# A change to a kernel

A Trainium2 kernel in raw Bass. Each change is traced through the code before it is run; then its result is given, and at the end why.

## The inputs

From the reference program:

~~~python
D_MODEL = 1024
BATCH = 1
SEQ = 512
DEPTH = 1
CHUNK = 64
HEAD_DIM = 64
RWKV_HEADS = 8
D_RWKV = RWKV_HEADS * HEAD_DIM
DECAY_LORA = 64
ICLR_LORA = 64
DECAY_SCALE = 0.606531
GN_EPS = 64e-5
ATT_HEADS = 8
D_ATT = ATT_HEADS * HEAD_DIM
IDX_HEADS = 8
IDX_DIM = 64
TOPK_MAX = 256
Q_BLOCK = 128
NORM_EPS = 1e-6
N_RWKV_COLS = 3 * D_RWKV + DECAY_LORA + ICLR_LORA + D_RWKV
N_DSA_COLS = 3 * D_ATT + D_ATT + IDX_HEADS * IDX_DIM + IDX_DIM + IDX_HEADS
N_MERGE_COLS = 2 * D_MODEL
N_IN = N_RWKV_COLS + N_DSA_COLS + N_MERGE_COLS
RWKV_SPLITS = (D_RWKV, 2 * D_RWKV, 3 * D_RWKV, 3 * D_RWKV + DECAY_LORA,
               3 * D_RWKV + DECAY_LORA + ICLR_LORA)
DSA_SPLITS = (D_ATT, 2 * D_ATT, 3 * D_ATT, 4 * D_ATT,
              4 * D_ATT + IDX_HEADS * IDX_DIM,
              4 * D_ATT + IDX_HEADS * IDX_DIM + IDX_DIM)
_first_inputs = first_inputs
_narrow_inputs = first_inputs
GRID_W = 64
CTX_LEN = 256
D_MIX = D_MODEL
CONV_CH = D_MIX // 2
CONV_WIDTH = 31
def setup_inputs(seed=0):
    out = dict(first_inputs(seed))
    for name, value in second_inputs(seed + 1).items():
        if name != "x":
            out[name + "_2"] = value
    for name, value in third_inputs(seed + 2).items():
        if name != "x":
            out[name + "_3"] = value
    return out
def setup_inputs(seed=0):
    import zlib
    import numpy as np
    out = dict(_drawn_inputs(seed))
    spreads = {}
    factors = {'q_gain': 5.89,
     'k_gain': 7.6,
     'b_mod_2': 2.92,
     'norm_mix_g_2': 8.0,
     'conv_b_2': 7.84,
     'conv_ln_g_2': 8.0,
     'conv_ln_b_2': 8.0,
     'rpb_2': 8.0,
     'norm_ffn_g_2': 6.184}
    for name, (base, spread) in spreads.items():
        noise = np.random.default_rng([zlib.crc32(name.encode()), seed]).standard_normal(out[name].shape)
        drawn = base * np.exp(spread * noise) if base else spread * noise
        out[name] = jnp.asarray(drawn.astype(out[name].dtype))
    for name, factor in factors.items():
        out[name] = (out[name] * factor).astype(out[name].dtype)
    return out
~~~

## The kernel

This version passes the check below. Parts that the changes do not touch are left out, as marked.

~~~python
from contextlib import ExitStack
import numpy as np
import concourse.bass as bass
from concourse import mybir
F32 = mybir.dt.float32
ALU = mybir.AluOpType
ACT = mybir.ActivationFunctionType
AXX = mybir.AxisListType.X
MUL, ADD, SUB, MAX, MIN = ALU.mult, ALU.add, ALU.subtract, ALU.max, ALU.min
P = 128
T = 512
D = 1024
KD = D // P
TB = T // P
L = 256
HD = 64
BIG = 1e30
BANKS = 8
# ... lines 19 to 21 left out
E_ = 16
CAP = 64
# ... lines 24 to 26 left out
        self.sem, self.total, self.base = sem, 0, 0
# ... lines 28 to 30 left out
    def at(self, n):
        return self.base + n
# ... lines 33 to 35 left out
    def __call__(self, ins, sig=None, step=1):
# ... lines 37 to 40 left out
    def after(self, sig, n):
        self.eng.wait_ge(sig.sem, sig.at(n))
# ... lines 43 to 70 left out
class Chip:
# ... lines 72 to 75 left out
        self.xT = sb("xT", [P, KD, T])
# ... lines 77 to 82 left out
        self.mod2 = sb("mod2", [P, 48, 2])
        self.sm = sb("small", [P, 192])
        self.eps = sb("eps", [P, 4])
        self.ps = ctx.enter_context(nc.psum_tensor("ps", [P, BANKS, 512], F32))
# ... lines 87 to 100 left out
    def v(self, name, i=0, n=None):
        a, w = AT[name]
        return self.vec[:, a + i:a + i + (n or 1)]
    def m(self, name):
        i = MASKS.index(name)
        return self.msk[:, i * P:(i + 1) * P]
    def m4(self, name):
        return self.m(name).unsqueeze(1).to_broadcast([P, 4, P])
    def slot(self, i, n=1, kt=None):
        a = self.W[:, i:i + n, :].rearrange("p s n -> p (s n)")
        return a.rearrange("p (k t) -> p k t", t=T)
# ... lines 112 to 128 left out
    def block_view(self, i):
        _, kt, c = self.plan[i]
        return self.ring[:, i % RING, 0:kt * c].rearrange("p (k c) -> p k c", k=kt)
    def block_wait(self, eng, i):
        eng.wait_ge(*self.arrived[i])
# ... lines 134 to 147 left out
def project(ch, nblocks, tiles, ahead=RING, extra_sync=None, vector_after=None, scalar_after=None):
    nc = ch.nc
    first = ch.used
    R = BANKS
# ... lines 152 to 164 left out
    for n, t in enumerate(tiles):
        ch.free_at[first + t[0]] = (ready.sem, ready.at(n + 1))
    with nc.Block() as block:
# ... lines 168 to 173 left out
        def _(pe):
            last = -1
            for n, t in enumerate(tiles):
                b, kind, where, src, ntok, ev = t
                i = first + b
                if b != last:
                    ch.block_wait(pe, i)
# ... lines 181 to 189 left out
                bank = ch.ps[:, n % R, :]
# ... lines 191 to 228 left out
    ch.used = first + nblocks
# ... lines 230 to 233 left out
def normalise(ch, src, dst, ntok, gain, shift, width=D):
# ... lines 235 to 318 left out
def block1_rwkv_projection(ch):
# ... lines 320 to 322 left out
    for b, (dst, first) in enumerate(outs):
        for j in range(1 if first == 12 else 4):
# ... lines 325 to 329 left out
            def part_v(v, dve, ps, sig, t8=t8, mu=mu, o=dst[:, j, :]):
                v(dve.tensor_copy(o[:, 0:1], t8[:, 0:1]))
                v(dve.scalar_tensor_tensor(o[:, 1:T], ps[:, 0:T - 1], mu, t8[:, 1:T], MUL, ADD), sig)
            tiles.append((b, "T", j * P, ch.hT, T, (part_a, part_v)))
    project(ch, 5, tiles, ahead=0)
def rwkv_prepare(ch):
# ... lines 336 to 346 left out
    ps = ch.ps
    with nc.Block() as block:
# ... lines 349 to 354 left out
        def _(dve):
# ... lines 356 to 363 left out
            for j in range(4):
                v(dve.tensor_tensor_scan(t4[:, j, :], keep, t2[:, j, :], 0.0, MUL, ADD), cum_ready)
# ... lines 366 to 371 left out
            for j in range(4):
                v(dve.tensor_scalar(t3[:, j, :], t3[:, j, :], 1.0, ch.v("k_a", j), SUB, MUL))
                v(dve.scalar_tensor_tensor(t3[:, j, :], t3[:, j, :], 1.0, kT[:, j, :], ADD, MUL))
# ... lines 375 to 423 left out
def rwkv_transpose(ch):
    nc, ps = ch.nc, ch.ps
    pairs = [(ch.slot(6), ch.slot(9)), (ch.slot(7), ch.slot(10)), (ch.slot(2), ch.slot(11)),
             (ch.slot(4), ch.rslot(7))]
    turned, copied = ch.counters("turned", "turned_copied")
    with nc.Block() as block:
        @block.tensor
        def _(pe):
            for n in range(16):
# ... lines 433 to 435 left out
                for j in range(4):
                    ins = pe.transpose(ps[:, n % 4, j * P:(j + 1) * P], src[:, j, (n % 4) * P:(n % 4 + 1) * P],
                                       ch.m("ident"))
                ins.then_inc(turned.sem, 1)
                turned.total += 1
        @block.scalar
        def _(act):
            a = Line(act, ch.S["scalar_step"])
            for n in range(16):
                a.after(turned, n + 1)
                a(act.copy(pairs[n // 4][1][:, n % 4, :], ps[:, n % 4, :]), copied)
def rwkv_within_chunks(ch):
    nc, ps = ch.nc, ch.ps
# ... lines 449 to 454 left out
    I4 = ch.m4("ident")
    products, evacuated = ch.counters("chunk_products", "chunk_evacuated")
    def head(half, b):
        h = 4 * half + b
        return h, slice(64 * (h % 2), 64 * (h % 2) + 64), h // 2
    def tok(s):
        return slice(s * P, (s + 1) * P)
    def steps(half):
        def gram(left, right):
            def f(b, s):
                h, rows, j = head(half, b)
                return left[rows, j, tok(s)], right[rows, j, tok(s)]
# ... lines 467 to 474 left out
        return [
            (gram(nT, bT), "mask", [(d, "mL16")]), (gram(bT, nT), "mask", [(xd, "mU16"), (xo, "mUoff")]),
            (gram(kdT, nT), "mask", [(lk, "mU")]),
            (mm(xd, d), "copy", d2), (mm(d, xd), "copy", xd2),
            (mm(d2, inv), "add", (inv, inv)),
            (mm(xd2, d2), "copy", d), (mm(d2, xd2), "copy", xd),
            (mm(d, inv), "add", (inv, inv)),
            (mm(xd, d), "copy", d2), (mm(d2, inv), "add", (inv, inv)),
            ("turn", "copy", xd2), (mm(xo, xd2), "copy", d2),
            (mm(d2, inv), "add", (d, inv)), (mm(d2, d), "add", (d, inv)), (mm(d2, d), "add", (d, inv)),
            (value(lk), "value", xd), ("w2", "w2", None), ("w1", "w1", None),
        ]
    with nc.Block() as block:
        @block.tensor
        def _(pe):
            n = 0
            for half in range(2):
                for left_right, how, _ in steps(half):
                    for b in range(4):
                        if n >= 4:
                            pe.wait_ge(evacuated.sem, evacuated.at(n - 3))
                        h, rows, j = head(half, b)
                        bank = ps[:, n % BANKS, :]
                        for s in range(4):
                            if left_right == "turn":
                                ins = pe.transpose(bank[:, tok(s)], inv[:, b, s, :], ch.m("ident"))
                            elif left_right == "w2":
                                ins = pe.matmul(bank[:, s * HD:(s + 1) * HD], d[:, b, s, :], xd[:, b, s, 0:HD],
                                                start=True, stop=True)
                            elif left_right == "w1":
                                ins = pe.matmul(bank[rows, tok(s)], nN[:, s, h * HD:(h + 1) * HD],
                                                d[:, b, s, :], start=True, stop=True)
                            else:
                                left, right = left_right(b, s)
                                ins = pe.matmul(bank[:, s * right.shape[-1]:(s + 1) * right.shape[-1]],
# ... lines 510 to 514 left out
        def _(dve):
            v = Line(dve, ch.S["vector_step"])
            n = 0
            for half in range(2):
                for left_right, how, out in steps(half):
                    for b in range(4):
                        h, rows, j = head(half, b)
                        v.after(products, n + 1)
                        flat = ps[:, n % BANKS, :]
                        bank = flat.rearrange("p (s t) -> p s t", t=P)
                        if how == "mask":
                            if len(out) == 2:
                                v(dve.tensor_tensor(out[0][0][:, b], bank, ch.m4(out[0][1]), MUL))
                                v(dve.tensor_tensor(inv[:, b], out[0][0][:, b], I4, ADD))
                            v(dve.tensor_tensor(out[-1][0][:, b], bank, ch.m4(out[-1][1]), MUL), evacuated)
                        elif how == "copy":
                            v(dve.tensor_copy(out[:, b], bank), evacuated)
                        elif how == "add":
                            v(dve.tensor_tensor(out[0][:, b], bank, out[1][:, b], ADD), evacuated)
                        elif how == "value":
                            v(dve.tensor_copy(xd[:, b, :, 0:HD], flat[:, 0:4 * HD].rearrange("p (s t) -> p s t", t=HD)),
                              evacuated)
                        elif how == "w2":
                            v(dve.tensor_copy(w2[:, :, h * HD:(h + 1) * HD],
                                              flat[:, 0:4 * HD].rearrange("p (s t) -> p s t", t=HD)), evacuated)
                        elif how == "w1":
                            v(dve.tensor_copy(w1T[rows, j, :], flat[rows, :]), evacuated)
                        n += 1
def rwkv_chain(ch):
    nc, ps = ch.nc, ch.ps
# ... lines 545 to 552 left out
    with nc.Block() as block:
        @block.tensor
        def _(pe):
            for c in range(7):
                s, rows = c // 2, slice(64 * (c % 2), 64 * (c % 2) + 64)
                if c > 0:
                    pe.wait_ge(s_ready.sem, s_ready.at(c + 1))
                    for j in range(4):
                        ins = pe.matmul(ps[rows, 0, j * P:(j + 1) * P], w1T[:, j, c * 64:(c + 1) * 64],
# ... lines 562 to 565 left out
                for j in range(4):
                    cols = slice(j * P, (j + 1) * P)
                    pe.matmul(ps[:, 1, cols], kN[rows, s, cols], vN[rows, s, cols], start=True, stop=False)
                    ins = pe.matmul(ps[:, 1, cols], bN[rows, s, cols], u[rows, s, cols], start=False, stop=True)
# ... lines 570 to 578 left out
        def _(dve):
            v = Line(dve, ch.S["vector_step"])
            v(dve.memset(states[0], 0.0), s_ready)
            for c in range(8):
                s, rows = c // 2, slice(64 * (c % 2), 64 * (c % 2) + 64)
                if c > 0:
                    v.after(u_sum, c)
                    v(dve.tensor_tensor(u[rows, s, :], ps[rows, 0, :], u[rows, s, :], ADD), u_ready)
                if c < 7:
                    v.after(s_sum, c + 1)
                    v(dve.tensor_tensor(tmp, ps[:, 1, :].rearrange("p (j t) -> p j t", t=P), bd, MUL))
                    v(dve.tensor_tensor(tmp, tmp, states[c], ADD))
                    v(dve.tensor_tensor(states[c + 1], tmp, end[:, :, c:c + 1].to_broadcast([P, 4, P]), MUL),
                      s_ready)
def rwkv_output(ch):
    nc, ps = ch.nc, ch.ps
# ... lines 595 to 603 left out
    with nc.Block() as block:
        @block.tensor
        def _(pe):
            for j in range(4):
                for e in range(2):
                    rows = slice(64 * e, 64 * e + 64)
                    for i, key in enumerate((bT, kdT)):
# ... lines 611 to 615 left out
                        for s in range(4):
                            cols = slice(s * P, (s + 1) * P)
                            ins = pe.matmul(ps[:, 2 * e + i, cols], key[rows, j, cols], rdT[rows, j, cols],
# ... lines 619 to 624 left out
                bank = 4 + j % 2
                for c in range(8):
                    pe.matmul(ps[:, bank, c * 64:(c + 1) * 64], states[c][:, j, :], rdT[:, j, c * 64:(c + 1) * 64],
                              start=c == 0, stop=False, skip_group_check=True)
                for e in range(2):
                    rows, hc = slice(64 * e, 64 * e + 64), slice((2 * j + e) * HD, (2 * j + e + 1) * HD)
                    for s in range(4):
                        cols = slice(s * P, (s + 1) * P)
                        pe.matmul(ps[rows, bank, cols], u[:, s, hc], mb[2 * e][:, s, :], start=False, stop=False,
                                  skip_group_check=True)
                        ins = pe.matmul(ps[rows, bank, cols], vN[:, s, hc], mb[2 * e + 1][:, s, :],
# ... lines 636 to 649 left out
        def _(dve):
# ... lines 651 to 657 left out
            for j in range(4):
                v.after(sums, j + 1)
                v(dve.scalar_tensor_tensor(cen[:, j, :], ps[:, j, :], -1.0 / HD, yT[:, j, :], MUL, ADD), cen_out)
# ... lines 661 to 663 left out
            for j in range(4):
                v(dve.tensor_scalar(cen[:, j, :], cen[:, j, :], ch.v("gn_w", j), ch.v("gn_b", j), MUL, ADD))
            v(dve.tensor_tensor(cen, cen, bonus, ADD))
# ... lines 667 to 669 left out
        def _(act):
            a = Line(act, ch.S["scalar_step"])
            for j in range(4):
                a.after(y_sum, j + 1)
                a(act.copy(yT[:, j, :], ps[:, 4 + j % 2, :]), y_out)
# ... lines 675 to 681 left out
def head_norm(ch, tiles, mask, width, eps_col=0):
    nc, ps = ch.nc, ch.ps
# ... lines 684 to 718 left out
def attention(ch, units, scale, sinks=False, sync_body=None):
    nc, ps = ch.nc, ch.ps
# ... lines 721 to 724 left out
    scores, softened, taken_max, expd, normed, turned, copied, summed, taken = ch.counters(
# ... lines 726 to 732 left out
    with nc.Block() as block:
# ... lines 734 to 738 left out
        def _(pe):
            for i in range(N + 3):
                if i < N:
# ... lines 742 to 744 left out
                    for k, c0 in u["keys"]:
                        n = k.shape[-1] if len(k.shape) == 2 else k.shape[-1] * k.shape[-2]
                        bank, off = 2 * (i % 2) + c0 // 512, c0 % 512
                        ins = pe.matmul(ps[:, bank, off:off + n], u["q"], k, start=True, stop=True)
                    ins.then_inc(scores.sem, 1)
                    scores.total += 1
                if 2 <= i < N + 2:
# ... lines 752 to 755 left out
                    for t in range(u["cols"] // P):
                        ins = pe.transpose(ps[:, 4 + t // 4, (t % 4) * P:(t % 4 + 1) * P],
                                           S[(i - 2) % 3][:, t * P:(t + 1) * P], ch.m("ident"))
                    ins.then_inc(turned.sem, 1)
                    turned.total += 1
                if i >= 3:
# ... lines 762 to 766 left out
                    for t, val in enumerate(vs):
                        ins = pe.matmul(ps[u["rows"], 6 + gi % 2, u["col"]:u["col"] + P], val,
# ... lines 769 to 772 left out
        def _(dve):
            v = Line(dve, ch.S["vector_step"])
            for i in range(N + 5):
                if i < N:
# ... lines 777 to 779 left out
                    if i >= 3:
                        v.after(turned, i - 2)
# ... lines 782 to 784 left out
                    for n, (b, c0, w) in enumerate(u["biases"]):
                        v(dve.scalar_tensor_tensor(s[:, c0:c0 + w], both[:, c0:c0 + w], scale, b, MUL, ADD),
# ... lines 787 to 795 left out
                if 1 <= i < N + 1:
                    u, stat = units[i - 1], st[:, (i - 1) % 4, :]
                    v.after(expd, i)
                    if sinks:
                        v(dve.tensor_tensor(stat[:, 2:3], stat[:, 2:3], stat[:, 4:5], ADD))
# ... lines 801 to 807 left out
        def _(act):
            a = Line(act, ch.S["scalar_step"])
            for i in range(N + 2):
# ... lines 811 to 816 left out
                if i >= 2:
                    u = units[i - 2]
                    a.after(turned, i - 1)
# ... lines 820 to 822 left out
                    a(act.copy(pT[(i - 2) % 2][:, 0:u["cols"]], both[:, 0:u["cols"]]), copied)
# ... lines 824 to 838 left out
def dsa_scores(ch):
    nc, ps = ch.nc, ch.ps
# ... lines 841 to 843 left out
    dots, relus, added = ch.counters("index_dots", "index_relus", "index_added")
    units = [(s, h) for s in range(1, 4) for h in range(8)]
    with nc.Block() as block:
        @block.tensor
        def _(pe):
            for i, (s, h) in enumerate(units):
                if i >= 4:
                    pe.wait_ge(relus.sem, relus.at(i - 3))
                rows, n = slice(64 * (h % 2), 64 * (h % 2) + 64), P * (s + 1)
                pe.matmul(ps[:, i % 4, 0:n], iq[rows, h // 2, s * P:(s + 1) * P], ik[rows, 0, 0:n],
# ... lines 854 to 856 left out
        def _(act):
            a = Line(act, ch.S["scalar_step"])
            for i, (s, h) in enumerate(units):
                a.after(dots, i + 1)
                if i >= 4:
                    a.after(added, i - 3)
# ... lines 863 to 865 left out
        def _(dve):
            v = Line(dve, ch.S["vector_step"])
            for i, (s, h) in enumerate(units):
# ... lines 869 to 871 left out
                if h == 0:
                    v(dve.tensor_scalar(score[:, s, 0:n], rel[:, i % 4, 0:n], w, None, MUL), added)
                else:
                    v(dve.scalar_tensor_tensor(score[:, s, 0:n], rel[:, i % 4, 0:n], w, score[:, s, 0:n], MUL, ADD),
                      added)
def dsa_select(ch):
    score, bias = ch.slot(8), ch.slot(7)
    best = ch.sm[:, 152:160]
    def run(v, dve):
        v(dve.tensor_copy(bias[:, 0, 0:P], ch.m("adm")))
        for s in range(1, 4):
            n = P * (s + 1)
            row = score[:, s, 0:n]
            v(dve.tensor_tensor(row[:, n - P:n], row[:, n - P:n], ch.m("adm"), ADD))
# ... lines 886 to 890 left out
def dsa_attention(ch):
    q, k, v, gate, bias, out = (ch.slot(0), ch.slot(1), ch.slot(3), ch.slot(4), ch.slot(7), ch.slot(11))
    units = []
    for h in range(8):
        rows, j = slice(64 * (h % 2), 64 * (h % 2) + 64), h // 2
        for s in range(4):
# ... lines 897 to 899 left out
            units.append(dict(
                q=q[rows, j, s * P:(s + 1) * P], keys=[(k[rows, j, 0:n], 0)],
                biases=[(bias[:, s, 0:n], 0, n)], plain=[], cols=n,
                values=[v[:, t, h * HD:(h + 1) * HD] for t in range(s + 1)],
                rows=rows, col=s * P, close=close if h % 2 == 1 and s == 3 else None))
    attention(ch, units, HD ** -0.5)
def block1(ch):
# ... lines 907 to 911 left out
    normalise(ch, ch.xT, ch.hT, T, gain, shift)
# ... lines 913 to 934 left out
    for b in range(2):
        for j in range(4):
            def part(v, dve, ps, sig, n=4 * b + j):
                v(dve.tensor_tensor(tmp[:, n % 4, :], ps, gb[:, n, :], MUL), sig)
                v(dve.tensor_tensor(merged[:, n, :], merged[:, n, :], tmp[:, n % 4, :], ADD))
# ... lines 940 to 942 left out
    for b in range(2):
        for j in range(4):
            def part(v, dve, ps, sig, n=4 * b + j):
                v(dve.scalar_tensor_tensor(ch.xT[:, n, :], ps, ch.mod1[:, 16 + n:17 + n], ch.xT[:, n, :], MUL, ADD), sig)
# ... lines 947 to 955 left out
def block2_modulation(ch):
    src = ch.sm[:, 8:24].rearrange("p (k c) -> p k c", c=2)
    tiles = [modulation_tile(ch, b, src, 2, ch.mod2[:, 4 * b:4 * b + 4, :], ch.v("b_mod_2", 4 * b, 4))
             for b in range(12)]
    project(ch, 12, tiles)
def block2_gains(ch):
    with ch.nc.Block() as block:
        @block.vector
        def _(dve):
            v = Line(dve, ch.S["vector_step"])
            for o, j, c, g in ((24, 8, 0, "norm_mix_g_2"), (32, 8, 1, "norm_mix_g_2"), (40, 32, 0, "norm_ffn_g_2")):
                v(dve.scalar_tensor_tensor(ch.sm[:, o:o + 8], ch.mod2[:, j:j + 8, c], 1.0, ch.v(g, 0, 8), ADD, MUL))
def conv_taps(ch, vpad, y):
    def run(v, dve):
        for j in range(4):
            for w in range(31):
                src, tap = vpad[:, j, w:w + T], ch.v("conv_w_2", 4 * w + j)
                if w == 0:
                    v(dve.tensor_scalar(y[:, j, :], src, tap, ch.v("conv_b_2", j), MUL, ADD))
                else:
                    v(dve.scalar_tensor_tensor(y[:, j, :], src, tap, y[:, j, :], MUL, ADD))
    return run
def conv_norm(ch, y):
    nc, ps = ch.nc, ch.ps
# ... lines 980 to 1015 left out
def neighbourhood_attention(ch):
# ... lines 1017 to 1030 left out
    for h in range(8):
        rows, j = slice(64 * (h % 2), 64 * (h % 2) + 64), h // 2
        def prepare(line, dve, h=h):
            line.after(loaded, 16 * (h + 1))
            t = tab[h % 2].rearrange("p (r c) -> p r c", c=64)
            line(dve.tensor_tensor(t, t, ch.m("win")[:, 0:64].unsqueeze(1).to_broadcast([P, 14, 64]), ADD))
        for s in range(4):
            def close(line, dve, ps, sig, j=j):
                line(dve.tensor_copy(out[:, j, :], ps), sig)
            units.append(dict(
                q=q[rows, j, s * P:(s + 1) * P], keys=[(k[rows, j, 0:512], 0), (k[rows, j, 512:768], 512)],
                biases=[(tab[h % 2][:, (6 - 2 * s) * 64:(6 - 2 * s) * 64 + 512], 0, 512)], plain=[(512, 256)],
                cols=768, values=[v[:, t, h * HD:(h + 1) * HD] for t in range(6)],
                rows=rows, col=s * P, close=close if h % 2 == 1 and s == 3 else None,
                prepare=prepare if s == 0 else None))
    attention(ch, units, HD ** -0.5, sync_body=load)
def block2_mixer(ch):
# ... lines 1048 to 1056 left out
    normalise(ch, ctxT, hcT, L, [ch.sm[:, 32 + i:33 + i] for i in range(8)], [ch.mod2[:, i, 1:2] for i in range(8)])
    normalise(ch, ch.xT, ch.hT, T, [ch.sm[:, 24 + i:25 + i] for i in range(8)], [ch.mod2[:, i, 0:1] for i in range(8)])
# ... lines 1059 to 1069 left out
        def part_a(a, act, ps, sig, j=j):
            a(act.activation(sig_g[:, j, :], ps, ACT.Sigmoid), sig)
        def part_v(v_, dve, ps, sig, j=j):
# ... lines 1073 to 1079 left out
    project(ch, 5, tiles, vector_after=conv_taps(ch, vpad, y))
# ... lines 1081 to 1083 left out
    for b in range(2):
        for j in range(4):
            def part(v_, dve, ps, sig, n=4 * b + j):
                v_(dve.scalar_tensor_tensor(ch.xT[:, n, :], ps, ch.mod2[:, 16 + n, 0:1], ch.xT[:, n, :], MUL, ADD), sig)
            tiles.append((b, "T", j * P, ch.slot(7, 2), T, (None, part)))
    project(ch, 2, tiles)
def route(ch):
    nc, ps = ch.nc, ch.ps
    wr = ch.slot(2).rearrange("p a t -> p (a t)")[:, 0:128].rearrange("p (k e) -> p k e", e=E_)
    hN = ch.slot(0, 2).rearrange("p a t -> p (a t)").rearrange("p (s d) -> p s d", d=D)
    aff, place = (ch.slot(3)[:, i, 0:64].rearrange("p (s e) -> p s e", e=E_) for i in (0, 1))
    row, sel, pos = (ch.slot(4)[0:E_, i, :] for i in (0, 1, 2))
    best = ch.sm[0:E_, 152:160]
    st = ch.sm[:, 96:104].rearrange("p (i s) -> p i s", s=4)
    aux, turned, copied, steps, expd = ch.counters("aux_loaded", "route_turned", "route_copied", "route_steps",
                                                  "route_exp")
    with nc.Block() as block:
# ... lines 1101 to 1105 left out
        def _(pe):
            pe.wait_ge(aux.sem, aux.at(16))
            for s in range(4):
                for k in range(KD):
                    ins = pe.matmul(ps[:, 0, s * E_:(s + 1) * E_], ch.hT[:, k, s * P:(s + 1) * P], wr[:, k, :],
                                    start=k == 0, stop=k == KD - 1)
            ins.then_inc(turned.sem, 1)
            for n in range(8):
                if n >= 4:
                    pe.wait_ge(copied.sem, copied.at(n - 3))
                for j in range(4):
                    k, s = 4 * (n % 2) + j, n // 2
                    ins = pe.transpose(ps[:, 1 + n % 4, j * P:(j + 1) * P], ch.hT[:, k, s * P:(s + 1) * P], ch.m("ident"))
                ins.then_inc(turned.sem, 1)
            pe.wait_ge(steps.sem, steps.at(1))
            for s in range(4):
                ins = pe.transpose(ps[0:E_, 5, s * P:(s + 1) * P], aff[:, s, :], ch.m("ident"))
            ins.then_inc(turned.sem, 1)
            pe.wait_ge(steps.sem, steps.at(2))
            for s in range(4):
                ins = pe.transpose(ps[:, 6, s * E_:(s + 1) * E_], pos[:, s * P:(s + 1) * P], ch.m("ident")[0:E_, 0:E_])
            ins.then_inc(turned.sem, 1)
            turned.total += 11
        @block.scalar
        def _(act):
            a = Line(act, ch.S["scalar_step"])
            a.after(expd, 1)
            a(act.activation(aff, aff, ACT.Exp), expd)
            for n in range(8):
                a.after(turned, n + 2)
                a(act.copy(hN[:, n // 2, (n % 2) * 512:(n % 2 + 1) * 512], ps[:, 1 + n % 4, :]), copied)
        @block.vector
        def _(dve):
            v = Line(dve, ch.S["vector_step"])
            v.after(turned, 1)
            logits = ps[:, 0, 0:64].rearrange("p (s e) -> p s e", e=E_)
            wide = st[:, 0, :].unsqueeze(2).to_broadcast([P, 4, E_])
            v(dve.tensor_reduce(st[:, 0, :], logits, AXX, MAX))
            v(dve.tensor_tensor(aff, logits, wide, SUB), expd)
            v.after(expd, 2)
            v(dve.tensor_reduce(st[:, 0, :], aff, AXX, ADD))
            v(dve.reciprocal(st[:, 0, :], st[:, 0, :]))
            v(dve.tensor_tensor(aff, aff, wide, MUL), steps)
            v.after(turned, 10)
            v(dve.tensor_copy(row, ps[0:E_, 5, :]))
            for _ in range(CAP // 8):
                v(dve.max(best, row))
                v(dve.match_replace(row, best, row, -1.0))
            v(dve.tensor_scalar(sel, row, 0.0, None, ALU.is_lt))
            v(dve.tensor_tensor_scan(pos, ch.eps[0:E_, 3:4].to_broadcast([E_, T]), sel, 0.0, MUL, ADD))
            v(dve.tensor_tensor(pos, pos, sel, MUL), steps)
            v.after(turned, 11)
            v(dve.tensor_copy(place, ps[:, 6, 0:64].rearrange("p (s e) -> p s e", e=E_)))
def experts(ch):
    nc, ps = ch.nc, ch.ps
    hN = ch.slot(0, 2).rearrange("p a t -> p (a t)").rearrange("p (s d) -> p s d", d=D)
# ... lines 1162 to 1168 stand in the diff
    hidT = ch.slot(7)[:, 0:2, :].rearrange("p a (i q c) -> p a i q c", q=2, c=CAP)
    y = ch.slot(7)[:, 2, :]
    iota = ch.m("iota")
    first = ch.used
    (oh_ready, gathered, xs_ready, gate_up, silus, hid_ready, turned, hidT_ready, down, y_ready,
     pw_ready, pw_turned, pwT_ready, scattered, added) = ch.counters(
        "onehot_ready", "gathered", "xs_ready", "gate_up_done", "silus", "hidden_ready", "hidden_turned",
        "hiddenT_ready", "down_done", "y_ready", "scatter_ready", "scatter_turned", "scatterT_ready", "scattered",
        "residual_added")
    for e in range(E_):
        for i in range(8):
            ch.free_at[first + 12 * e + i] = (gate_up.sem, gate_up.at(4 * e + i // 2 + 1))
        for i in range(4):
            ch.free_at[first + 12 * e + 8 + i] = (down.sem, down.at(4 * e + i + 1))
    with nc.Block() as block:
        @block.sync
        def _(sp):
# ... lines 1186 to 1196 stand in the diff
                                        start=s == 0, stop=s == 3)
# ... lines 1198 to 1231 stand in the diff
                            ins = pe.matmul(ps[64 * q:64 * q + 64, 7, :], hidT[:, f // 8, f % 4, (f // 4) % 2, :],
# ... lines 1233 to 1283 stand in the diff
    block2_gains(ch)
    block2_mixer(ch)
    normalise(ch, ch.xT, ch.hT, T, [ch.sm[:, 40 + i:41 + i] for i in range(8)], [ch.mod2[:, 24 + i, 0:1] for i in range(8)])
    route(ch)
    experts(ch)
    normalise(ch, ch.xT, ch.xT, T, [ch.v("norm_final_g_2", i) for i in range(8)], None)
def block2_plan(A):
    out = blocks(A["w_mod_2"], 0, 6144) + blocks(A["w_in_2"], 0, 2560) + blocks(A["w_out_2"], 0, 1024)
    for e in range(E_):
        g, u = blocks(A["w_gate_2"][e], 0, FE), blocks(A["w_up_2"][e], 0, FE)
        out += g[0:2] + u[0:2] + g[2:4] + u[2:4]
        for i in range(4):
            w = A["w_down_2"][e, i * 512:(i + 1) * 512, :].rearrange("(k p) c -> p k c", p=P)
            out.append(([(w, 0, D)], 4, D))
    return out
def even_gating(ch):
    nc, ps = ch.nc, ch.ps
    u, z = ch.slot(0, 2), ch.slot(4, 2)
    v = ch.slot(2, 2).rearrange("p a t -> p (a t)").rearrange("p (s d) -> p s d", d=D)
    c = ch.slot(6, 2).rearrange("p a t -> p (a t)")
    gain, shift, bs, ws = c[:, 0:D], c[:, D:2 * D], c[:, 2 * D:2 * D + 512], c[:, 2 * D + 512:3 * D]
    tmp = ch.slot(8)
    stats = ch.sm[:, 0:48].rearrange("p (s i c) -> p s i c", s=4, c=6)
    mv = ch.sm[:, 48:56].rearrange("p (s c) -> p s c", c=2)
    loaded, var_ready, root, normed, mixed = ch.counters("aux_loaded", "var_ready", "ln_root", "ln_normed", "mixed")
    with nc.Block() as block:
        @block.sync
        def _(sp):
            sp.dma_start(c[:, 0:3 * D], ch.A["gmlp"]).then_inc(loaded.sem, 16)
            loaded.total += 16
        @block.vector
        def _(dve):
            line = Line(dve, ch.S["vector_step"])
            for s in range(4):
                for i in range(2):
                    line(dve.bn_stats(stats[:, s, i, :], v[:, s, i * 512:(i + 1) * 512]))
                line(dve.bn_aggr(mv[:, s, :], stats[:, s].rearrange("p i c -> p (i c)")),
# ... lines 1321 to 1324 left out
            for s in range(4):
                line(dve.tensor_scalar(v[:, s, :], v[:, s, :], mv[:, s, 0:1], mv[:, s, 1:2], SUB, MUL))
                line(dve.tensor_tensor(v[:, s, :], v[:, s, :], gain, MUL))
                line(dve.tensor_tensor(v[:, s, :], v[:, s, :], shift, ADD), normed)
            for k in range(8):
# ... lines 1330 to 1333 left out
                line(dve.tensor_tensor(t.rearrange("p (s t) -> p s t", t=P),
                                       ps[:, k, :].rearrange("p (s t) -> p s t", t=P), b, ADD))
# ... lines 1336 to 1353 left out
def window_attention(ch):
# ... lines 1355 to 1364 left out
    for h in range(8):
        g = h // 4
        def prepare(line, dve, h=h):
            if h == 0:
                line.after(loaded, 16)
            line(dve.scalar_tensor_tensor(bias[h % 2], dist, -2.0 ** -(h + 1), mask, MUL, ADD))
        for s in range(4):
# ... lines 1372 to 1375 left out
            units.append(dict(
                q=q[:, h, s * P:(s + 1) * P], keys=[(k[:, g, t0 * P:t1 * P], 0)],
                biases=[(bias[h % 2][:, c0:c0 + n], 0, n)], plain=[], cols=n,
                values=[v[:, t, g * P:(g + 1) * P] for t in range(t0, t1)], rows=slice(0, P), col=s * P,
                close=close if s == 3 else None, prepare=prepare if s == 0 else None, sink=ch.v("attn_sink_3", h)))
    attention(ch, units, P ** -0.5, sinks=True, sync_body=load)
def add_to_stream(ch, source, per, nblocks):
    tiles = []
    for b in range(nblocks):
        for j in range(per):
            def part(v, dve, ps, sig, n=per * b + j):
                v(dve.tensor_tensor(ch.xT[:, n, :], ps, ch.xT[:, n, :], ADD), sig)
            tiles.append((b, "T", j * P, source, T, (None, part)))
    project(ch, nblocks, tiles)
def even_layer(ch):
    normalise(ch, ch.xT, ch.hT, T, [ch.v("norm_g_even_3", i) for i in range(8)], None)
# ... lines 1392 to 1427 left out
def odd_project(ch, G):
# ... lines 1429 to 1433 left out
    for d, dst in ((0, F), (1, B)):
        for j in range(4):
# ... lines 1436 to 1439 left out
            def part_v(v, dve, ps, sig, o=dst[:, j, :], k=kd[d][:, j, :], lb=lb, om=om):
                v(dve.tensor_scalar(o, o, om, lb, MUL, ADD))
                v(dve.tensor_scalar(k, o, -1.0, 1.0, MUL, ADD), sig)
# ... lines 1443 to 1448 left out
    def scans(v, dve, ps, sig):
        v(dve.memset(keep, 1.0))
        v(dve.memset(keep.rearrange("p (c t) -> p c t", t=64)[:, :, 0:1], 0.0))
        for j in range(4):
            v(dve.tensor_tensor_scan(F[:, j, :], keep, F[:, j, :], 0.0, MUL, ADD))
        for j in range(4):
            v(dve.tensor_tensor_scan(B[:, j, ::-1], keep, B[:, j, ::-1], 0.0, MUL, ADD), sig if j == 3 else None)
    def exps(a, act, ps, sig):
# ... lines 1457 to 1460 left out
        a(act.copy(I[:, 0, :], ps), sig)
# ... lines 1462 to 1477 left out
def odd_recurrence(ch, G):
    nc, ps = ch.nc, ch.ps
# ... lines 1480 to 1488 left out
    turned, natural, kv, stepped, grams, masked, summed, squared, sums, rooted, done = ch.counters(
        "end_keys_turned", "end_keys_natural", "kv_products", "states_stepped", "odd_grams", "odd_masked",
        "odd_summed", "odd_squared", "odd_sums", "odd_rooted", "odd_heads_done")
    with nc.Block() as block:
        @block.tensor
        def _(pe):
            for d in range(2):
                for s in range(4):
                    for h in range(4):
                        ins = pe.transpose(ps[:, 4 * d + s, h * P:(h + 1) * P], ed[d][:, h, s * P:(s + 1) * P],
                                           ch.m("ident"))
                ins.then_inc(turned.sem, 1)
                turned.total += 1
            def gram(h):
# ... lines 1503 to 1505 left out
                for d in range(2):
                    for s in range(4):
                        cols = slice(s * P, (s + 1) * P)
# ... lines 1509 to 1511 left out
            def output(h):
# ... lines 1513 to 1515 left out
                bank = 4 + h % 2
                for s in range(4):
                    pe.matmul(ps[:, bank, s * P:(s + 1) * P], I[:, s, h * P:(h + 1) * P], aT[h % 2][:, s, :],
                              start=s == 0, stop=False, skip_group_check=True)
                for c in range(8):
                    cols = slice(c * 64, (c + 1) * 64)
                    for d in range(2):
                        if (c > 0) if d == 0 else (c < 7):
                            ins = pe.matmul(ps[:, bank, cols], state(d, c)[:, h, :], qd[d][:, h, cols], start=False,
# ... lines 1525 to 1531 left out
            for i in range(7):
                for d in range(2):
                    c = i if d == 0 else 7 - i
                    s, rows = c // 2, slice(64 * (c % 2), 64 * (c % 2) + 64)
# ... lines 1536 to 1539 left out
                    for h in range(4):
                        cols = slice(h * P, (h + 1) * P)
                        ins = pe.matmul(ps[:, d, cols], ed[d][rows, s, cols], I[rows, s, cols], start=True, stop=True)
# ... lines 1543 to 1558 left out
        def _(dve):
            v = Line(dve, ch.S["vector_step"])
            def mask(h):
# ... lines 1562 to 1567 left out
                v(dve.tensor_tensor(aT[h % 2], aT[h % 2], b[1], ADD), masked)
# ... lines 1569 to 1574 left out
            for i in range(7):
                for d in range(2):
# ... lines 1577 to 1582 left out
                    else:
                        v(dve.tensor_tensor(new, state(d, c), end[d][:, :, c:c + 1].to_broadcast([P, 4, P]), MUL))
                        v(dve.tensor_tensor(new, new, got, ADD), stepped)
# ... lines 1586 to 1593 left out
        def _(act):
            a = Line(act, ch.S["scalar_step"])
            for d in range(2):
                a.after(turned, d + 1)
                for s in range(4):
                    a(act.copy(ed[d][:, s, :], ps[:, 4 * d + s, :]), natural)
# ... lines 1600 to 1604 left out
def odd_layer(ch):
    normalise(ch, ch.xT, ch.hT, T, [ch.v("norm_g_odd_3", i) for i in range(8)], None)
# ... lines 1607 to 1611 left out
def block3(ch):
    even_layer(ch)
    odd_layer(ch)
    normalise(ch, ch.xT, ch.xT, T, [ch.v("final_norm_g_3", i) for i in range(8)], None)
# ... lines 1616 to 1626 left out
        ch = Chip(nc, ctx, A, plan(A))
# ... lines 1628 to 1633 left out
def write_out(ch, out):
    done = ch.counter("output_written")
    with ch.nc.Block() as block:
        @block.sync
        def _(sp):
            sp.dma_start(out.rearrange("(k p) t -> p k t", p=P), ch.xT[:, :, :]).then_inc(done.sem, 16)
# ... lines 1640 to 1643 left out
def laid_out(inputs):
# ... lines 1645 to 1654 left out
    arrays["xT"] = np.ascontiguousarray(np.asarray(inputs["x"])[0].T)
# ... lines 1656 to 1668 left out
    rows = [np.broadcast_to(np.asarray(inputs[n]).reshape(1, -1), (P, np.asarray(inputs[n]).size))
            for n in ("gmlp_ln_g_3", "gmlp_ln_b_3", "gmlp_b_s_3")]
    mixers = np.asarray(inputs["gmlp_w_s_3"])[0].transpose(2, 0, 1).reshape(P, 512)
    arrays["gmlp"] = np.ascontiguousarray(np.concatenate(rows + [mixers], 1))
# ... lines 1673 to 1685 left out
~~~

## The check

Each version is built for the chip and then run in the instruction-level simulator with its race detector on. The run must end, and the outputs must be finite and agree with the reference within bounds. A version can fail by a data race, a semaphore race, a deadlock, NaN or inf, wrong values, a read of memory that it has not written, or a refusal by the build. The simulator fills memory that was never written with NaN and refuses most reads of bytes that still belong to an earlier tile.

## Change 1, to the kernel above

~~~diff
--- before.py
+++ after.py
@@ -1162,7 +1162,7 @@
     aff, place = (ch.slot(3)[:, i, 0:64].rearrange("p (s e) -> p s e", e=E_) for i in (0, 1))
     oh = ch.slot(4)[:, 0, 0:256].rearrange("p (s c) -> p s c", c=CAP)
     pw = ch.slot(4)[:, 1, :].rearrange("p (s c) -> p s c", c=P)
-    pwT = ch.slot(4)[:, 2, :]
+    pwT = ch.slot(4)[:, 2, :], ch.slot(4)[:, 3, :]
     xs = ch.slot(5)[:, 0, :].rearrange("p (k c) -> p k c", c=CAP)
     sil = ch.slot(6)[:, 0:2, :]
     hid = ch.slot(6)[:, 2:4, :]
@@ -1186,11 +1186,10 @@
             ch.stream(sp, first + 12 * E_ + RING)
         @block.tensor
         def _(pe):
-            for e in range(E_):
-                b0 = first + 12 * e
+            def gather(e):
                 pe.wait_ge(oh_ready.sem, oh_ready.at(e + 1))
                 if e > 0:
-                    pe.wait_ge(added.sem, added.at(8 * e))
+                    pe.wait_ge(xs_ready.sem, xs_ready.at(e))
                 for k in range(KD):
                     for s in range(4):
                         ins = pe.matmul(ps[:, 0, k * CAP:(k + 1) * CAP], hN[:, s, k * P:(k + 1) * P], oh[:, s, :],
@@ -1198,34 +1197,67 @@
                 ins.then_inc(gathered.sem, 1)
                 gathered.total += 1
                 pe.wait_ge(pw_ready.sem, pw_ready.at(e + 1))
+                if e > 0:
+                    pe.wait_ge(added.sem, added.at(8 * e))
                 for s in range(4):
                     ins = pe.transpose(ps[:, 5, s * P:(s + 1) * P], pw[:, s, :], ch.m("ident"))
                 ins.then_inc(pw_turned.sem, 1)
                 pw_turned.total += 1
+            def gate_and_up(e, n):
+                b0 = first + 12 * e + 2 * n
+                w = [ch.block_view(b0 + q) for q in range(2)]
+                ch.block_wait(pe, b0)
+                ch.block_wait(pe, b0 + 1)
+                if e > 0:
+                    pe.wait_ge(hid_ready.sem, hid_ready.at(2 * e - 1 + n // 2))
+                for k in range(KD):
+                    for q in range(2):
+                        ins = pe.matmul(ps[64 * q:64 * q + 64, 1 + n, :], xs[:, k, :], w[q][:, k, :],
+                                        start=k == 0, stop=k == KD - 1)
+                ins.then_inc(gate_up.sem, 1)
+                gate_up.total += 1
+            def scatter(e):
+                pe.wait_ge(y_ready.sem, y_ready.at(e + 1))
+                for n in range(8):
+                    q, bank = n // 4, 5 + n % 2
+                    if n < 2:
+                        pe.wait_ge(hidT_ready.sem, hidT_ready.at(2 * e + 2))
+                    else:
+                        pe.wait_ge(added.sem, added.at(8 * e + n - 1))
+                    rows = slice(64 * q, 64 * q + 64)
+                    pe.matmul(ps[:, bank, :], y[rows, (n % 4) * P:(n % 4 + 1) * P], pwT[e % 2][rows, :], start=True,
+                              stop=True).then_inc(scattered.sem, 1)
+                    scattered.total += 1
+            gather(0)
+            for e in range(E_):
                 pe.wait_ge(xs_ready.sem, xs_ready.at(e + 1))
-                for n in range(4):
-                    w = [ch.block_view(b0 + 2 * n + q) for q in range(2)]
-                    ch.block_wait(pe, b0 + 2 * n)
-                    ch.block_wait(pe, b0 + 2 * n + 1)
-                    for k in range(KD):
-                        for q in range(2):
-                            ins = pe.matmul(ps[64 * q:64 * q + 64, 1 + n, :], xs[:, k, :], w[q][:, k, :],
-                                            start=k == 0, stop=k == KD - 1)
-                    ins.then_inc(gate_up.sem, 1)
-                    gate_up.total += 1
-                for p in range(2):
-                    pe.wait_ge(hid_ready.sem, hid_ready.at(2 * e + p + 1))
-                    if p == 0:
-                        pe.wait_ge(pwT_ready.sem, pwT_ready.at(e + 1))
-                    for i in range(4):
-                        ins = pe.transpose(ps[:, 5 + p, i * P:(i + 1) * P], hid[:, p, i * P:(i + 1) * P], ch.m("ident"))
-                    ins.then_inc(turned.sem, 1)
-                    turned.total += 1
+                gate_and_up(e, 0)
+                gate_and_up(e, 1)
+                if e > 0:
+                    scatter(e - 1)
+                gate_and_up(e, 2)
+                gate_and_up(e, 3)
+                if e > 0:
+                    pe.wait_ge(added.sem, added.at(8 * e))
+                pe.wait_ge(hid_ready.sem, hid_ready.at(2 * e + 1))
                 for i in range(4):
-                    w = ch.block_view(b0 + 8 + i)
-                    ch.block_wait(pe, b0 + 8 + i)
-                    if i == 0:
-                        pe.wait_ge(hidT_ready.sem, hidT_ready.at(2 * e + 2))
+                    ins = pe.transpose(ps[:, 6, i * P:(i + 1) * P], hid[:, 0, i * P:(i + 1) * P], ch.m("ident"))
+                ins.then_inc(turned.sem, 1)
+                if e + 1 < E_:
+                    gather(e + 1)
+                pe.wait_ge(hid_ready.sem, hid_ready.at(2 * e + 2))
+                pe.wait_ge(pwT_ready.sem, pwT_ready.at(min(e + 2, E_)))
+                for i in range(4):
+                    ins = pe.transpose(ps[:, 5, i * P:(i + 1) * P], hid[:, 1, i * P:(i + 1) * P], ch.m("ident"))
+                ins.then_inc(turned.sem, 1)
+                turned.total += 2
+                if e > 0:
+                    pe.wait_ge(y_ready.sem, y_ready.at(e))
+                for i in range(4):
+                    w = ch.block_view(first + 12 * e + 8 + i)
+                    ch.block_wait(pe, first + 12 * e + 8 + i)
+                    if i % 2 == 0:
+                        pe.wait_ge(hidT_ready.sem, hidT_ready.at(2 * e + 1 + i // 2))
                     for t in range(4):
                         f = 4 * i + t
                         for q in range(2):
@@ -1233,51 +1265,62 @@
                                             w[:, t, q * 512:(q + 1) * 512], start=f == 0, stop=f == 15)
                     ins.then_inc(down.sem, 1)
                     down.total += 1
-                pe.wait_ge(y_ready.sem, y_ready.at(e + 1))
-                for n in range(8):
-                    q, bank = n // 4, (0, 6)[n % 2]
-                    if n >= 2:
-                        pe.wait_ge(added.sem, added.at(8 * e + n - 1))
-                    rows = slice(64 * q, 64 * q + 64)
-                    pe.matmul(ps[:, bank, :], y[rows, (n % 4) * P:(n % 4 + 1) * P], pwT[rows, :], start=True,
-                              stop=True).then_inc(scattered.sem, 1)
-                    scattered.total += 1
+            scatter(E_ - 1)
         @block.scalar
         def _(act):
             a = Line(act, ch.S["scalar_step"])
-            for e in range(E_):
+            def gathered_parts(e):
                 a.after(gathered, e + 1)
                 a(act.copy(xs, ps[:, 0, :].rearrange("p (k c) -> p k c", c=CAP)), xs_ready)
                 a.after(pw_turned, e + 1)
-                a(act.copy(pwT, ps[:, 5, :]), pwT_ready)
+                a(act.copy(pwT[e % 2], ps[:, 5, :]), pwT_ready)
+            gathered_parts(0)
+            for e in range(E_):
                 for p in range(2):
                     a.after(gate_up, 4 * e + 2 * p + 1)
-                    if p == 0 and e > 0:
-                        a.after(hid_ready, 2 * e)
+                    if e > 0:
+                        a.after(hid_ready, 2 * e - 1 + p)
                     a(act.activation(sil[:, p, :], ps[:, 1 + 2 * p, :], ACT.Silu), silus)
-                for p in range(2):
-                    a.after(turned, 2 * e + p + 1)
-                    a(act.copy(hidT[:, p], ps[:, 5 + p, :].rearrange("p (i q c) -> p i q c", q=2, c=CAP)), hidT_ready)
+                a.after(turned, 2 * e + 1)
+                a(act.copy(hidT[:, 0], ps[:, 6, :].rearrange("p (i q c) -> p i q c", q=2, c=CAP)), hidT_ready)
+                if e + 1 < E_:
+                    gathered_parts(e + 1)
+                a.after(turned, 2 * e + 2)
+                a(act.copy(hidT[:, 1], ps[:, 5, :].rearrange("p (i q c) -> p i q c", q=2, c=CAP)), hidT_ready)
         @block.vector
         def _(dve):
             v = Line(dve, ch.S["vector_step"])
-            for e in range(E_):
+            def selectors(e):
+                if e > 0:
+                    v.after(pw_turned, e)
                 for s in range(4):
                     v(dve.tensor_scalar(oh[:, s, :], iota[:, 0:CAP], place[:, s, e:e + 1], None, ALU.is_equal),
                       oh_ready if s == 3 else None)
                 for s in range(4):
                     v(dve.tensor_scalar(pw[:, s, :], iota, place[:, s, e:e + 1], aff[:, s, e:e + 1], ALU.is_equal, MUL),
                       pw_ready if s == 3 else None)
-                for p in range(2):
-                    v.after(gate_up, 4 * e + 2 * p + 2)
-                    v.after(silus, 2 * e + p + 1)
-                    v(dve.tensor_tensor(hid[:, p, :], sil[:, p, :], ps[:, 2 + 2 * p, :], MUL), hid_ready)
+            def hidden(e, p):
+                v.after(gate_up, 4 * e + 2 * p + 2)
+                v.after(silus, 2 * e + p + 1)
+                if e > 0:
+                    v.after(turned, 2 * e - 1 + p)
+                v(dve.tensor_tensor(hid[:, p, :], sil[:, p, :], ps[:, 2 + 2 * p, :], MUL), hid_ready)
+            def add(e):
+                for n in range(8):
+                    v.after(scattered, 8 * e + n + 1)
+                    v(dve.scalar_tensor_tensor(ch.xT[:, n, :], ps[:, 5 + n % 2, :], ch.mod2[:, 40 + n, 0:1],
+                                               ch.xT[:, n, :], MUL, ADD), added)
+            selectors(0)
+            for e in range(E_):
+                hidden(e, 0)
+                if e > 0:
+                    add(e - 1)
+                if e + 1 < E_:
+                    selectors(e + 1)
+                hidden(e, 1)
                 v.after(down, 4 * e + 4)
                 v(dve.tensor_copy(y, ps[:, 7, :]), y_ready)
-                for n in range(8):
-                    v.after(scattered, 8 * e + n + 1)
-                    v(dve.scalar_tensor_tensor(ch.xT[:, n, :], ps[:, (0, 6)[n % 2], :], ch.mod2[:, 40 + n, 0:1],
-                                               ch.xT[:, n, :], MUL, ADD), added)
+            add(E_ - 1)
     ch.used = first + 12 * E_
 def block2(ch):
     block2_modulation(ch)
~~~

### Trace

1. Hunks in order.
- Hunk 1: `pwT` becomes a pair, `ch.slot(4)[:, 2, :]` and `[:, 3, :]`.
- Hunk 2: PE gets `gather(e)`. It writes bank 0, then bank 5, and waits on `oh_ready`, `xs_ready`, `pw_ready` and `added`.
- Hunk 3: PE gets `gate_and_up(e, n)` (banks 1 to 4) and `scatter(e)` (banks 5 and 6). The main loop places `scatter(e - 1)` between gate/up pairs, and `gather(e + 1)` between the two `hid` transposes (bank 6, then bank 5). Down stays in bank 7.
- Hunk 4: the final `scatter(E_ - 1)`. ScalarE gets `gathered_parts`, with `pwT[e % 2]`. VectorE gets `selectors`, `hidden` and `add`, with `add(e - 1)` run in iteration e and `add(E_ - 1)` last.

2. New operand `pwT[1]`. The slots are viewed as four rows of T=512, and other code reads `ch.slot(4)[:, i, ...]` in the same style. Row 3 lies inside slot 4. `oh` is in row 0 and `pw` in row 1, so rows 2 and 3 do not touch them. `act.copy(pwT[e % 2], ps[:, 5, :])` is [128, 512] on both sides and writes row 3 for e=1 before `scatter(1)` would read it. Shape and place are in order.

3. PE, start. `gather(0)` waits `oh_ready` 1, writes 512 columns of bank 0 and raises `gathered` to 1. It waits `pw_ready` 1, transposes `pw` into bank 5 and raises `pw_turned` to 1. With e=0 both guarded waits are skipped. VectorE's `selectors(0)` feeds both waits with no wait of its own. Nothing blocks here.

4. ScalarE, start. `gathered_parts(0)` waits `gathered` 1 and copies bank 0 to `xs` (`xs_ready` 1), then waits `pw_turned` 1 and copies bank 5 to `pwT[0]` (`pwT_ready` 1).

5. PE, loop e=0. `xs_ready` 1 is met. `gate_and_up(0, 0)` to `(0, 3)` fill banks 1 to 4 and raise `gate_up` to 4, `scatter` being skipped. The weights come through `block_wait`; gate/up of expert 0 is the first 8 blocks, as in `free_at[first + 12 * e + i]`. The streaming code is left out, but `gate_up` still counts four per expert, matching `gate_up.at(4 * e + i // 2 + 1)`.

6. Does VectorE reach `hid_ready` 1? `hidden(0, 0)` waits `gate_up` 2 and `silus` 1. ScalarE issues the p=0 Silu after `gate_up` 1. Both are met, so `hid_ready` becomes 1. PE passes `hid_ready.at(1)`, transposes `hid[:, 0]` into bank 6 and raises `turned` to 1.

7. Could `selectors(1)` overwrite `oh` or `pw` while `gather(0)` still reads them? VectorE runs it after `hidden(0, 0)` because `e + 1 < E_`. It starts with `v.after(pw_turned, e)`, which is `pw_turned` 1. That increment sits on the last transpose of `pw`. Matmuls complete in program order by the Trainium skill's TensorE page, so the earlier reads of `oh` are finished too. Closed by that wait. `oh_ready` and `pw_ready` reach 2.

8. PE now runs `gather(e + 1)`, which is `gather(1)`; inside it the parameter e is 1.
- `pe.wait_ge(oh_ready.sem, oh_ready.at(e + 1))` asks for 2: met.
- `pe.wait_ge(xs_ready.sem, xs_ready.at(e))` asks for 1: met. This also orders the rewrite of bank 0 behind ScalarE's copy of it.
- The bank 0 matmuls raise `gathered` to 2.
- `pw_ready.at(2)`: met.
- `pe.wait_ge(added.sem, added.at(8 * e))` asks for `added` 8.

9. Who brings `added` to 8? The only increments of `added` are in VectorE's `add(e)`, eight per call. `added.at(8)` needs all of `add(0)`. Each step of `add(0)` waits `scattered` n+1, from 1 to 8. `scattered` is raised only in PE's `scatter`, and `scatter(0)` is issued from the loop at e=1, through `if e > 0: scatter(e - 1)`. PE's queue is at `gather(1)` inside the loop at e=0, ahead of that. So PE waits for `added` 8, and the first of those eight increments needs a matmul that stands behind the wait in the same instruction stream.

10. Could the argument be misread, so that the wait asks only for what is already finished? The separate wait in the main loop, `pe.wait_ge(added.sem, added.at(8 * e))` under `if e > 0`, uses the loop's e and is skipped at e=0. The line in `gather` uses its own parameter, and `def gather(e)` shadows the loop variable. `at(n)` returns `self.base + n`, so the target is eight increments past the base. Nothing printed raises `added` elsewhere.

11. The other engines at that moment.
- VectorE: after `selectors(1)` it runs `hidden(0, 1)` on `gate_up` 4 and `silus` 2, so `hid_ready` is 2. It then stops at `v.after(down, 4)`. `down` needs PE past `gather(1)`.
- ScalarE: `turned` 1 is met, and it copies bank 6 to `hidT[:, 0]`. `gathered_parts(1)` sees `gathered` 2 and rewrites `xs`; that is behind all gate/up matmuls of expert 0, as these come earlier in PE order. It then stops at `pw_turned` 2, which PE raises only after the blocked wait.
- Sync streams until the ring has no free block and waits on PE.

All four are held by PE, and PE is held by itself.

12. Would a later trip matter? In the middle, `gather(6)` in iteration 5 would ask for `added` 48, while `scatter(5)` runs in iteration 6: the same cycle. At the last trip, e=15, `gather` is not called, but that trip is never reached.

13. Anything that fails before the stop? Up to it, banks 1 to 4 are read by VectorE and ScalarE only after their `gate_up` counts. Silu p reads bank 1+2p after `gate_up` 2p+1, while PE writes bank 2+2p: a different bank. Bank 0 goes PE, ScalarE, PE through `xs_ready`. Bank 5 is written once and read once after `pw_turned` 1; its rewrite is behind the blocked wait. Bank 6 is written once and read after `turned` 1. Transposes, copies and ALU operations are of the same kinds as before, so no operand rule is newly met.

14. Weighing. The wait for `added.at(8 * e)` in `gather`, placed for the rewrite of bank 5, lands one expert too early once `gather(e + 1)` is issued ahead of `scatter(e)`. The cycle PE wait, `add(0)`, `scatter(0)`, PE order is present on every schedule and is met in the first expert. No race or bad value was found before it. The forecast is a deadlock, with `added` short of its target by eight.

Verdict before the run: it deadlocks (chance of passing: 2 in 100).

### Result

The version deadlocked.

~~~text
DeadlockException: Deadlock detected!
simulate(): machine quiescent with 15 timeline(s) still parked — deadlock:
  Core 0: PE waits for DVE, DVE waits for PE.
  Core 0: PE is stuck at I-9137 (Matmult, kernel.py:1203): residual_added (Sem181) is 0 and must be >= 8. DVE I-12309 (TensorScalarPtr, kernel.py:1311) would add 1, but comes 5 instructions after I-12301, where DVE is stuck; 127 more instructions would add to it.
  Core 0: DVE is stuck at I-12301 (TensorCopy, kernel.py:1322): down_done (Sem175) is 0 and must be >= 4. PE I-9156 (Matmult, kernel.py:1264) would add 1, but comes 17 instructions after I-9137, where PE is stuck; 63 more instructions would add to it.
  Core 0: PL is stuck at I-13133 (EventSemaphore): barrier_Pool_Activation_PE_DVE_SP_gather (Sem96) is 0 and must be >= 4. ACT I-13124 (Drain, just before kernel.py:248) wou
~~~

## Trying a fix

Steps 8 and 9 found it: PE is stuck in gather(1), with residual_added 0 of 8, and DVE on down_done 0 of 4. Bank 5 before gather(e) was last read by add(e - 2) or the pwT copy, so the wait can ask for 8 * (e - 1) and pwT_ready e.

~~~diff
--- before.py
+++ after.py
@@ -1199,5 +1199,6 @@
                 pe.wait_ge(pw_ready.sem, pw_ready.at(e + 1))
                 if e > 0:
-                    pe.wait_ge(added.sem, added.at(8 * e))
+                    pe.wait_ge(pwT_ready.sem, pwT_ready.at(e))
+                    pe.wait_ge(added.sem, added.at(8 * (e - 1)))
                 for s in range(4):
                     ins = pe.transpose(ps[:, 5, s * P:(s + 1) * P], pw[:, s, :], ch.m("ident"))
~~~

At gather(e + 1) the new target is 8 * e, which scatter(e - 1), issued earlier in the same loop trip, can meet. The wait on pwT_ready names the last read of bank 5 before its first reuse, where no scatter intervenes; ScalarE needs nothing later from PE for it. Waits on hid_ready, turned, y_ready and hidT_ready were recounted and close no further cycle. The remaining risk is a race on reused tiles that the deadlock hid. Chance of passing: 90 in 100.

The patched version passed the check.

The run confirms that the deadlock is gone and that no other fault shows in the simulator; the patched version was not run on a chip. The patch cures the fault and gives up no part of the change. The new `added` wait orders nothing further: in `gather(1)` it asks for no increment, and in every later call the loop has already waited for the same target. The `pwT_ready` wait orders nothing further from `gather(2)` on, because the previous trip has already waited for that count. No further place needs mending.

## Why change 1 failed

An in-order stream cannot pass a wait whose increment depends on its own later instructions; the rule follows from the code's waits and the order within each stream. Before the change, the same wait was harmless: the top of the loop for e came after the scatter of e - 1 in PE's stream, so every matmul behind the awaited increments had already been issued.

A chip would hang as well: the Trainium skill's page on debugging hangs lists unsatisfiable dependencies or semaphore waits as a usual cause.

The trace in hindsight. The forecast was right. Step 9 decided it: the first of the eight increments "needs a matmul that stands behind the wait in the same instruction stream". The message agrees and confirms step 11's `down` wait on VectorE. Its totals also fit: 1 + 127 = 128 increments of `added`, 16 times 8, and 1 + 63 = 64 of `down`, 16 times 4. One slip in step 11: "All four are held by PE" follows a list of three, VectorE, ScalarE and Sync. Its statement about Sync ("streams until the ring has no free block") rests on left-out streaming lines. Step 10 settled the doubt over the shadowed e. The pass of the patched version bears out step 14, which found the wait "one expert too early".

To carry over. When work for a later iteration is moved ahead of work of the current one, recompute every wait in the moved code with its new argument, and check that no awaited increment depends, directly or through other engines, on an instruction that stands behind that wait in the same stream.
